# A change to a kernel

A Trainium2 kernel in raw Bass. Each change is traced through the code before it is run; then its result is given, and at the end why.

## The inputs

From the reference program:

~~~python
D_MODEL = 1024
BATCH = 1
SEQ = 1024
DEPTH = 1
CTX_LEN = 256
GRID_W = 64
MIX_WIDTH = D_MODEL
HY_WIDTH = MIX_WIDTH // 2
HG_WIDTH = MIX_WIDTH - HY_WIDTH
HG_HEADS = 4
HG_HEAD_DIM = HG_WIDTH // HG_HEADS
HY_ORDER = 2
HY_SHORT = 3
HY_BANDS = 16
HY_POS_DIM = 2 * HY_BANDS + 1
HY_FILTER_HIDDEN = 64
HY_DECAY_TARGET = 1e-2
HY_FAST_DECAY = 0.3
HY_SLOW_DECAY = 1.5
HY_WINDOW_SHIFT = 0.05
CHUNK = 64
N_EXPERTS = 16
CAPACITY_FACTOR = 2
EXPERT_FF = 2 * D_MODEL
IN_COLS = 3 * HY_WIDTH + 5 * HG_WIDTH
EPS = 1e-6
DEPTH_2 = 2
MIX_W = D_MODEL
FOURIER_W = MIX_W // 4
FOURIER_GROUPS = 4
FOURIER_GD = FOURIER_W // FOURIER_GROUPS
POOL_W = MIX_W // 4
POOL_WINDOWS = (2, 4, 8, 16)
POOL_GD = POOL_W // len(POOL_WINDOWS)
ATTN_W = MIX_W - FOURIER_W - POOL_W
QK_DIM = 64
V_DIM = 2 * QK_DIM
N_HEADS = ATTN_W // V_DIM
QK_W = N_HEADS * 2 * QK_DIM
Q_BLOCK = 128
ROPE_THETA = 10000.0
A_OFF = 0
B_OFF = A_OFF + FOURIER_W
Q_OFF = B_OFF + POOL_W
K_OFF = Q_OFF + QK_W
def setup_inputs(seed=0):
    out = dict(first_inputs(seed))
    for name, value in second_inputs(seed + 1).items():
        if name != "x":
            out[name + "_2"] = value
    return out
def setup_inputs(seed=0):
    import zlib
    import numpy as np
    out = dict(_drawn_inputs(seed))
    spreads = {}
    factors = {'ctx': 8.0,
     'c_ctx': 8.0,
     'hy_conv_b': 5.138,
     'hy_pos_b1': 3.801,
     'hy_freq1': 8.0,
     'hy_pos_b2': 3.218,
     'hy_freq2': 8.0,
     'hy_norm_g': 5.101,
     'hg_lb': 5.534,
     'hg_norm_g': 7.145,
     'norm2_g': 4.88,
     'ctx_2': 2.706,
     'norm_g_2': 4.217,
     'qk_norm_g_2': 8.0,
     'lam_vecs_2': 8.0,
     'subln_g_2': 7.177}
    for name, (base, spread) in spreads.items():
        noise = np.random.default_rng([zlib.crc32(name.encode()), seed]).standard_normal(out[name].shape)
        drawn = base * np.exp(spread * noise) if base else spread * noise
        out[name] = jnp.asarray(drawn.astype(out[name].dtype))
    for name, factor in factors.items():
        out[name] = (out[name] * factor).astype(out[name].dtype)
    return out
~~~

## The kernel

This version passes the check below. Parts that the changes do not touch are left out, as marked.

~~~python
import math
from contextlib import ExitStack, contextmanager
import concourse.bass as bass
import numpy as np
from concourse import mybir
F32 = mybir.dt.float32
F32R = mybir.dt.float32r
BF16 = mybir.dt.bfloat16
U32 = mybir.dt.uint32
ALU = mybir.AluOpType
ACT = mybir.ActivationFunctionType
AX = mybir.AxisListType.X
P = 128
D = 1024
KD = D // P
SEQ = 1024
# ... lines 17 to 21 left out
GRID = 64
# ... lines 23 to 41 left out
        self.sem, self.n = sem, 0
# ... lines 43 to 48 left out
        self.sem, self.base = sem, 0
    def at(self, k):
        return self.base + 16 * k
    def close(self, k):
        self.base += 16 * k
class Core:
# ... lines 55 to 58 left out
        self.dve = Chain(self.sem("dve_step_done"))
        self.act = Chain(self.sem("act_step_done"))
        self.pool = Chain(self.sem("pool_step_done"))
        self.load = [Lane(self.sem(f"load_done_{i}")) for i in range(12)]
# ... lines 63 to 66 left out
    def stored(self, eng, lanes):
        for lane in lanes:
            eng.wait_ge(lane.sem, lane.at(0))
# ... lines 70 to 76 left out
        self.core, self.nc, self.name = core, core.nc, name
# ... lines 78 to 82 left out
    def sb(self, name, shape, dt=F32):
        return self.stack.enter_context(self.nc.sbuf_tensor(f"{self.name}_{name}", shape, dt))
# ... lines 85 to 88 left out
        core = self.core
# ... lines 90 to 97 left out
        core = self.core
        mine, core.used_sems = core.used_sems, []
# ... lines 100 to 143 left out
        raw = [st.sb(f"raw{i}", [P, KD, BANK]) for i in range(RING)]
# ... lines 145 to 271 left out
        self.core, self.nc = core, core.nc
        self.jobs = [("col", g) for g in self.COLS] + [("row", g) for g in self.ROWS] + [("late", i) for i in range(LATE_EARLY)]
        self.N, self.NC, self.NR = len(self.jobs), len(self.COLS), len(self.ROWS)
        self.raw = [st.sb(f"vec{i}", [P, KD // 2, BANK]) for i in range(self.SLOTS)]
# ... lines 276 to 300 left out
        for to, g in self.bias_of:
# ... lines 302 to 349 left out
        core, c0 = self.core, 4 * self.COLS[0]
# ... lines 351 to 385 left out
    def close(self):
        for r in range(2):
            self.kept[r].close((self.N - self.NC) // 2)
# ... lines 389 to 391 left out
        self.core, self.nc = core, core.nc
# ... lines 393 to 430 left out
class LateMods:
    RING, ROWS, N = 3, 4, len(LATE)
    def __init__(self, core, st):
        self.core, self.nc = core, core.nc
        self.raw = [st.sb(f"raw{i}", [P, KD, BANK]) for i in range(self.RING)]
# ... lines 436 to 438 left out
        self.lane, self.kept = core.load[9:9 + self.RING], core.hstore[0:self.ROWS]
    def load(self, sp, j):
        if j >= self.RING:
            sp.wait_ge(self.done, j - self.RING + 1)
        sp.dma_start(self.raw[j % self.RING][:, :, :], late_weights(self.core, LATE_EARLY + j, 0, KD)
                     ).then_inc(self.lane[j % self.RING].sem, 16)
    def products(self, pe, j, k0=0, k1=KD):
        if k0 == 0:
            if j >= 2:
                pe.wait_ge(self.copied, j - 1)
            pe.wait_ge(self.lane[j % self.RING].sem, self.lane[j % self.RING].at(j // self.RING + 1))
# ... lines 450 to 465 left out
    def close(self):
        for r in range(self.RING):
            self.lane[r].close(len(range(r, self.N - LATE_EARLY, self.RING)))
        for r in range(self.ROWS):
            self.kept[r].close(len(range(r, self.N - LATE_EARLY, self.ROWS)))
def stage_front(core, name, segs, order, groups, rope=None, space=None, late=None, given=None, follow=False, mod=None,
# ... lines 472 to 498 left out
    with Stage(core, name) as st:
# ... lines 500 to 557 left out
        def x_loaded(eng, t):
            lane, count = x_lane(t)
            eng.wait_ge(lane.sem, lane.at(count))
# ... lines 561 to 571 left out
        with st.block() as block:
# ... lines 573 to 701 left out
            def _(act):
# ... lines 703 to 719 left out
                def modulate(t):
# ... lines 721 to 724 left out
                    for k in range(4):
                        last = nc.scalar.activation(whole[t % 2][:, k, :], bank[4 + 2 * (t % 2)][:, k * P:(k + 1) * P],
                                                    ACT.Identity, bias=sh[:, k:k + 1], scale=sc[:, k:k + 1])
# ... lines 728 to 987 left out
                        for j in range(sums.NC, sums.NC + sums.NR):
                            if i == sums.last_job(j) + 1:
                                sums.add_bias(dve, j)
                    a, b = rope_at(i - 1), rope_at(i - 2)
                    if a is not None:
                        total(a)
                    if b is not None:
                        rotate(b)
                    if 0 <= i < N and i == final[jobs[i][0]] and jobs[i][0] + 1 < G:
                        for k in range(KD):
                            split_low(jobs[i][0] + 1, k)
        for j in range(RX):
            core.load[j].close(len(range(j, n, RX)) - (1 if ahead and j < 2 else 0))
        for j in range(2 if ahead else 0):
            core.load[8 + j].close(1)
        if late is not None:
            core.load[10].close(3)
        for j in range(KP):
            core.load[RX + j].close(G)
        if vectors:
            sums.close()
        for j in range(RS):
            core.hstore[j].close(len(range(j, len(plain), RS)))
        for j in range(2 if R else 0):
            core.hstore[RS + j].close(stores_of(j, R))
        if space:
            for j in range(2):
                core.store[j].close(NT // 2)
HY_RAW, HY_EARLY = 2, 3
class HyenaStart:
    def __init__(self, core):
        win, wave, w_in, skip = core.filter_in
        rest = win[:, :, :].rearrange("p j c -> p (j c)")
        self.raw = [rest[:, i * SEQ:(i + 1) * SEQ] for i in range(HY_RAW)]
        self.fold = [[rest[:, HY_RAW * SEQ + (2 * i + s) * (SEQ // 2):HY_RAW * SEQ + (2 * i + s + 1) * (SEQ // 2)]
# ... lines 1023 to 1034 stand in the diff
    step(nc.vector.scalar_tensor_tensor(m[:, :, 1:GRID], r[:, :, 0:GRID - 1], w[0], m[:, :, 1:GRID], ALU.mult, ALU.add))
    return nc.vector.scalar_tensor_tensor(m[:, :, 0:GRID - 1], r[:, :, 1:GRID], w[2], m[:, :, 0:GRID - 1], ALU.mult, ALU.add)
def hyena_fold(core, n, tile, natural):
    half = SEQ // 2
    add, sub = core.hyena_start.fold[n % 2]
    lo, hi = tile[:, 1:half], tile[:, SEQ - 1:half:-1] if natural else tile[:, half + 1:SEQ]
    core.nc.gpsimd.tensor_copy(add[:, 0:1], tile[:, half:half + 1])
    core.nc.gpsimd.tensor_copy(sub[:, 0:1], tile[:, 0:1])
    core.nc.gpsimd.tensor_tensor(add[:, 1:half], lo, hi, ALU.add)
    return core.nc.gpsimd.tensor_tensor(sub[:, 1:half], lo, hi, ALU.subtract)
def stage_filter(core, name="filter"):
    nc, io = core.nc, core.io
    HF = NT // 2
    RS = 6
    with Stage(core, name) as st:
        st.sb("inputs", [P, KD * BANK + 4 * D])
        win, wave, w_in, skip = core.filter_in
        tab = [st.sb("cos", [P, NT, SEQ // 2]), st.sb("sin", [P, NT, SEQ // 2])]
        wave_high, hs = st.sb("wave_high", [P, SEQ], F32R), st.sb("hs", [P, SEQ], F32R)
        w_fold = st.sb("w_fold", [P, 2, 2, HY])
        w_high, w_low = (st.sb(k, [P, 2, 2, HY], F32R) for k in ("w_high", "w_low"))
        lag0 = st.sb("lag0", [P, 2])
        fold = [[st.sb(f"sum{o}", [P, NT, HY]), st.sb(f"dif{o}", [P, NT, HY])] for o in range(2)]
        whole, first = [st.sb(f"abs{i}", [P, 2, HY]) for i in range(2)], [st.sb(f"first{i}", [P, HY]) for i in range(2)]
        acc = [st.sb(f"acc{o}", [P, HY]) for o in range(2)]
        eo = [[st.sb(f"{c}{i}", [P, HY]) for i in range(2)] for c in ("even", "odd")]
        gain = [st.sb(f"gain{o}", [P, HY]) for o in range(2)]
        ones = st.sb("ones", [P, P])
        out = [st.sb(f"out{i}", [P, HY]) for i in range(RS)]
        bank = st.banks(8)
        windows, tables, high, split, wfold, whigh, wsplit, taps, windowed, summed, normed, gains, spec, scaled, \
            final, ones_set, absd = (st.sem(k) for k in (
                "windows", "tables", "wave_high", "wave_split", "w_fold", "w_high", "w_split", "taps",
                "windowed", "summed", "normed", "gains", "spec", "scaled", "final", "ones", "abs"))
        core.hyena_start = start = HyenaStart(core)
        conv_done = st.sem("conv")
        pairs = [(o, f, s) for o in range(2) for f in range(HF) for s in range(2)]
        NPAIR = len(pairs) // 2
        with st.block() as block:
            @block.sync
            def _(sp):
# ... lines 1076 to 1079 left out
                for i, (o, f, s) in enumerate(pairs):
                    if i == NPAIR + 1:
                        sp.wait_ge(windowed, 2 * NT)
                        sp.wait_ge(wsplit, 2)
                        for c in range(HY_RAW):
# ... lines 1085 to 1156 left out
            def _(pool):
                core.pool(pool, nc.gpsimd.memset(ones[:, :], 1.0))
                nc.gpsimd.memset(w_low[HFF:P, :, :, :].bitcast(F32), 0.0).then_inc(ones_set, 1)
                for i, (o, f, s) in enumerate(pairs):
# ... lines 1161 to 1168 left out
                    if i in (NPAIR + 5, NPAIR + 6):
                        c = i - NPAIR - 5
                        pool.wait_ge(conv_done, c + 1)
                        hyena_fold(core, c, start.mix[c], True)
            @block.vector
            def _(dve):
# ... lines 1175 to 1249 left out
                for i in range(NPAIR, 2 * NPAIR):
                    scale(i)
                    c = {NPAIR + 2: 0, NPAIR + 3: 1, NPAIR + 6: 2}.get(i)
                    if c is not None:
                        lane = core.load[c % HY_RAW]
                        dve.wait_ge(lane.sem, lane.at(c // HY_RAW + 1))
                        short_conv(core, step, c, start.mix[c]).then_inc(conv_done, 1)
        for j in range(RS):
            core.hstore[j].close(len(range(j, 2 * len(pairs), RS)))
        for j in range(HY_RAW):
            core.load[j].close(len(range(j, HY_EARLY, HY_RAW)))
        core.load[8].close(2)
        core.load[9].close(4)
        core.load[10].close(2)
        core.load[11].close(1)
class HgrnHead:
    def __init__(self, region):
        TL = NT + NC_
        at = [0]
        def take(n):
            at[0] += n
            return region[:, at[0] - n:at[0]]
        tiles = lambda ap: ap.rearrange("p (t c) -> p t c", c=P)
        self.z = [take(TL * P) for d in range(2)]
        self.f = [tiles(z) for z in self.z]
        self.gates = tiles(take(TL * P))
        self.x_flat = take(2 * TL * P)
        self.x = [tiles(self.x_flat[:, d * TL * P:(d + 1) * TL * P]) for d in range(2)]
        self.carry = tiles(take(TL * P))
        self.kx_flat = take(2 * TL * P)
        self.kx = [tiles(self.kx_flat[:, d * TL * P:(d + 1) * TL * P]) for d in range(2)]
        self.k1 = tiles(take(NT * P))
        self.ksum = tiles(take(NT * P))
        self.q = take(NT * P)
        self.kh_flat = [take(TL * P) for d in range(2)]
        self.kh = [tiles(k) for k in self.kh_flat]
        self.whole1, self.last1 = take(TL), take(TL)
        self.dec = [take(TL) for d in range(2)]
        self.rest = region[:, at[0]:]
def stage_hyena(core, name="hyena"):
# ... lines 1290 to 1302 stand in the diff
            return forward[:, at[0] - n:at[0]]
        fwd = [take(4 * TH).rearrange("p (j k) -> p j k", k=TH) for s in range(2)]
        spec = [take(4 * HY).rearrange("p (q c) -> p q c", c=HY) for f in range(RSP)]
        u = [take(4 * HY).rearrange("p (j c) -> p j c", c=HY) for s in range(2)]
        wide = [take(4 * HY) for f in range(2)]
        head = core.hgrn_head = HgrnHead(forward)
        inv = [st.sb("inv_add", [P, FT, TH]), st.sb("inv_sub", [P, FT, TH])]
        fs = start.fold
        G = [st.sb("p", [P, 2 * FT + 1, HY]), st.sb("q", [P, 2 * FT + 1, HY])]
        term = [[st.sb(f"term{i}{j}", [P, HY]) for j in range(4)] for i in range(2)]
        copied = start.spare
        sm, df = term[0][0], term[0][1]
        ones = st.sb("ones", [P, P])
        bank = st.banks(8)
        hg_gates, hg_f, hg_q, hg_log_f, hg_log_k, hg_x, hg_kx, hg_carried, zeroed = (st.sem(k) for k in (
            "hg_sigmoid", "hg_f", "hg_q", "hg_log_f", "hg_log_k", "hg_x", "hg_kx", "hg_carried", "zeroed"))
        (table, lohi, folded, last_folded, turned, u_ready, odd_done, spectrum, half_copied, parted, released, p_ready, q_ready,
         p_summed, p_paired, q_paired, q_last, back, b_copied, used, sided, y_done, squared, ssq, ones_set) = (
             st.sem(k) for k in (
                 "table", "lohi", "folded", "last_folded", "turned", "u_ready", "odd_done", "spectrum", "half_copied", "parted",
                 "released", "p_ready", "q_ready", "p_summed", "p_paired", "q_paired", "q_last", "back", "b_copied",
                 "used", "sided", "y_done", "squared", "ssq", "ones"))
# ... lines 1325 to 1331 stand in the diff
        def unit(n):
            o, i = divmod(n, UN)
            f, s = divmod(i, 2)
            b = ring[o][i % 3]
            return o, f, s, bank[b], bank[b + 1]
        def result(n):
            o, c = divmod(n, CH)
            b = (ring[o][2], ring[o][0], ring[o][1], turning[o])[c]
            return bank[b], bank[b + 1]
        def spectrum_rows(o, s, f):
            return core.spectra[o, s].rearrange("(m f p) c -> f p m c", m=2, p=P)[f]
        def sides(i):
            return [wide[i % 2][:, r * SEQ:(r + 1) * SEQ].rearrange("p (r c) -> p r c", c=GRID) for r in range(2)]
        with st.block() as block:
            @block.sync
            def _(sp):
                tables = {4: ("t_fwd_sub", fwd[1], fwd_table[1]), 6: ("t_inv_add", inv[0], table), 7: ("t_inv_sub", inv[1], table)}
                load_hyena_raw(core, sp, HY_EARLY)
                sp.dma_start(fwd[0], io["t_fwd_add"].rearrange("(j p) k -> p j k", p=P)).then_inc(fwd_table[0], 16)
                for i in range(HY_EARLY + 1, 3 * CH):
                    if i in tables:
                        src, dst, loaded = tables[i]
                        sp.dma_start(dst if i == 4 else dst[:, :, :], io[src].rearrange("(j p) k -> p j k", p=P)
                                     ).then_inc(loaded, 16)
                    if i - RAW >= HY_EARLY:
                        sp.wait_ge(used, i - RAW - HY_EARLY + 1)
                    load_hyena_raw(core, sp, i)
                sp.wait_ge(spectrum, 2 * UN)
                for d in range(2):
                    row = (16 + 4 * d) * P
                    sp.dma_start(head.z[d], core.proj_t[row:row + P, :]).then_inc(core.load[8 + d].sem, 16)
                sp.wait_ge(used, 3 * CH - HY_EARLY)
                sp.dma_start(head.q, core.proj_t[12 * P:13 * P, 0:SEQ]).then_inc(core.load[10].sem, 16)
            @block.gpsimd
            def _(pool):
                core.stored(pool, core.hstore[0:6])
                nc.gpsimd.memset(ones[:, :], 1.0).then_inc(ones_set, 1)
                for o in range(2):
                    for c in range(CH):
# ... lines 1371 to 1373 left out
                        if n >= HY_EARLY:
                            pool.wait_ge(lohi, n + 1 - HY_EARLY)
                        pool.wait_ge(turned, 2 * (n - 1))
                        hyena_fold(core, n, mix[c], o == 0).then_inc(folded, 1)
                    for f in range(FT):
                        F, Q = o * FT + f, o * (FT - 1) + f
# ... lines 1380 to 1389 left out
                        if f == FT - 1:
# ... lines 1391 to 1401 left out
            def _(act):
# ... lines 1403 to 1417 left out
                    act.wait_ge(hg_x, 1)
                    act.wait_ge(zeroed, 2)
                    nc.scalar.activation(head.last1, head.f[1][:, :, P - 1], ACT.Ln)
                    nc.scalar.activation(head.gates[:, :, 0:1], head.carry[:, :, 0:1], ACT.Copy)
                    nc.scalar.activation(head.gates[:, :, 1:P], head.f[1][:, :, 0:P - 1], ACT.Ln).then_inc(hg_log_f, 1)
                def head_carried(act):
                    act.wait_ge(hg_kx, 2)
                    act.wait_ge(hg_x, 2)
                    nc.scalar.activation(head.dec[0], head.x[0][:, :, P - 1], ACT.Exp)
                    nc.scalar.activation(head.kh[0], head.kh[0], ACT.Exp)
                    nc.scalar.activation(head.dec[1], head.whole1, ACT.Exp, scale=-1.0)
                    nc.scalar.activation(head.kh[1], head.kx[1], ACT.Exp).then_inc(hg_carried, 1)
                def place_u(m):
                    c = m % CH
                    for s in range(2):
                        act.wait_ge(turned, 2 * m + s + 1)
                        nc.scalar.activation(u[s][:, :, c * P:(c + 1) * P],
                                             bank[turning[m // CH] + s][:, :].rearrange("p (j c) -> p j c", c=P),
                                             ACT.Copy).then_inc(u_ready, 1)
                def load_spectrum(F):
                    o, f = divmod(F, FT)
                    if F >= RSP:
                        act.wait_ge(q_ready, F - RSP + 1)
                    for s in range(2):
                        act.dma_start(spec[F % RSP][:, 2 * s:2 * s + 2, :], spectrum_rows(o, s, f)
                                      ).then_inc(core.load[4 + F % RSP].sem, 16)
                def copy_half(n):
                    o, f, s, even, odd = unit(n)
                    act.wait_ge(odd_done, n + 1)
                    if n >= 2:
                        act.wait_ge(parted, n - 1)
                    nc.scalar.activation(copied[n % 2], odd[:, :], ACT.Copy).then_inc(half_copied, 1)
                def side_term(i, r):
                    w0, b0 = AT_A["hy_conv_w"], AT_A["hy_conv_b"]
                    if r == 0:
                        lane, count = raw_lane(i)
# ... lines 1454 to 1463 stand in the diff
                    if r == 2:
                        last.then_inc(sided, 1)
                def side_terms(i):
                    for r in range(3):
                        side_term(i, r)
                def copy_result(n):
                    o, c = divmod(n, CH)
                    act.wait_ge(back, n + 1)
                    act.wait_ge(parted, UN * (o + 1))
                    if c >= 2:
                        act.wait_ge(y_done if o else lohi, c - 1 if o else CH - HY_EARLY + c - 1)
                    nc.scalar.activation(copied[n % 2], result(n)[1][:, :], ACT.Copy).then_inc(b_copied, 1)
                def square(c):
                    act.wait_ge(y_done, c + 1)
                    core.act(act, nc.scalar.activation(mix[CH + c][:, :], mix[2 * CH + c][:, :], ACT.Square))
                    nc.scalar.activation(mix[c][:, :], mix[2 * CH + c][:, :], ACT.Copy,
                                         scale=core.col_a[:, AT_A["hy_norm_g"] + c:AT_A["hy_norm_g"] + c + 1]
# ... lines 1481 to 1488 stand in the diff
                        place_u(1)
                        core.stored(act, core.hstore[0:6])
                        for F in range(RSP):
                            load_spectrum(F)
                        place_u(2)
                        place_u(3)
                    for f in range(FT):
                        for s in range(2):
                            if o and f == 0:
                                act.wait_ge(lohi, CH - HY_EARLY + CH - 1 + s)
                            copy_half(UN * o + 2 * f + s)
                            for i, r in SIDES.get((o, 2 * f + s), []):
                                side_term(i, r)
                        if f and FT * o + f + 1 < 2 * FT:
                            load_spectrum(FT * o + f + 1)
                    if o == 0:
                        load_spectrum(FT + 1)
                        copy_result(0)
                        side_terms(8)
                        copy_result(1)
# ... lines 1509 to 1518 stand in the diff
                        copy_result(CH)
                        head_forward_logs(act)
                        copy_result(CH + 1)
                        square(0)
                        head_backward_logs(act)
                        copy_result(CH + 2)
                        square(1)
                        copy_result(CH + 3)
                        square(2)
                        square(3)
                        head_carried(act)
                for c in range(CH):
                    act.wait_ge(core.hstore[c].sem, core.hstore[c].at(1))
            @block.tensor
            def _(pe):
                def turn(n):
                    if n == 2 * CH - 1:
                        pe.wait_ge(last_folded, 1)
                    elif n >= 2:
                        pe.wait_ge(folded, n - 1)
                    if n == CH:
                        pe.wait_ge(lohi, CH - HY_EARLY + 1)
                    for s in range(2):
                        if 2 * n + s >= 2:
                            pe.wait_ge(u_ready, 2 * n + s - 1)
                        for j in range(4):
                            at = j // 2 + 2 * P * (j % 2)
                            last = nc.tensor.transpose(bank[turning[n // CH] + s][:, j * P:(j + 1) * P],
                                                       fs[n % 2][s][:, at:at + 2 * P - 1:2], core.ident[:, :])
                        last.then_inc(turned, 1)
                def forward(n, c0, c1):
                    o, f, s, even, odd = unit(n)
                    i, w = n % UN, slice(c0 * P, c1 * P)
                    if i >= 3:
                        pe.wait_ge(released, n - 2)
                    elif o:
                        pe.wait_ge(lohi, CH - HY_EARLY + i + 2)
                    pe.wait_ge(u_ready, 2 * (CH * o + c1))
                    if n < 2:
                        pe.wait_ge(fwd_table[s], 16)
                    for half, to in ((1, odd), (0, even)):
                        more = half == 0 and s == 0
                        for k in range(2):
                            j = 2 * half + k
                            last = nc.tensor.matmul(to[:, w], fwd[s][:, j, f * P:(f + 1) * P], u[s][:, j, w],
                                                    start=(k == 0), stop=(k == 1 and not more))
                        if more:
                            last = nc.tensor.matmul(to[:, w], ones[0:1, :], u[1][0:1, 0, w], start=False, stop=True)
                        if c1 == CH:
                            last.then_inc(spectrum if half == 0 else odd_done, 1)
                def back_term(n, f, r, h):
                    o, c = divmod(n, CH)
                    a, b, e = slots(o, f)
                    return nc.tensor.matmul(result(n)[r][:, h * HB:(h + 1) * HB], G[r][:, b if h else e, c * P:(c + 1) * P],
                                            inv[r][:, f, h * HB:(h + 1) * HB], start=(f == 0), stop=(f == FT - 1))
                def edge(n, f):
                    o, c = divmod(n, CH)
                    nc.tensor.matmul(result(n)[1][:, 0:1], G[0][:, slots(o, f)[2], c * P:(c + 1) * P], ones[:, 0:1],
                                     start=False, stop=False)
                def first_half(n, f):
                    o = n // CH
                    pe.wait_ge(p_paired, FT * o + f + 1)
                    back_term(n, f, 0, 0)
                    if f < FT - 1:
                        pe.wait_ge(q_paired, (FT - 1) * o + f + 1)
                    else:
                        pe.wait_ge(q_last, o + 1)
                        edge(n, f)
                    back_term(n, f, 1, 0)
                    if f < FT - 1:
                        edge(n, f)
                def second_half(n):
                    for r in range(2):
                        for f in range(FT):
# ... lines 1593 to 1602 stand in the diff
                            pe.wait_ge(released, UN * o + 8)
                            for f in range(FT - 1):
                                first_half(n, f)
                        first_half(n, FT - 1)
                        second_half(n)
                        if o == 0 and c == 2:
                            turn(CH)
                def square_sums(c):
                    pe.wait_ge(squared, c + 1)
                    for t in range(NT):
                        last = nc.tensor.matmul(bank[0][:, NT * c + t:NT * c + t + 1], mix[CH + c][:, t * P:(t + 1) * P],
                                                ones[:, 0:1], start=True, stop=True)
                    return last
                for c in range(3):
                    turn(c)
                pe.wait_ge(ones_set, 1)
                for o in range(2):
                    forward(o * UN, 0, 3)
                    turn(o * CH + 3)
                    forward(o * UN, 3, CH)
                    for i in range(1, UN):
                        forward(o * UN + i, 0, CH)
                    if o == 0:
                        pe.wait_ge(table, 32)
                    inverse(o)
                    if o == 0:
                        turn(CH + 1)
                        turn(CH + 2)
                for c in range(CH):
                    last = square_sums(c)
                last.then_inc(ssq, 1)
            @block.vector
            def _(dve):
                step = lambda ins: core.dve(dve, ins)
                def conv(i):
                    lane, count = raw_lane(i)
                    dve.wait_ge(lane.sem, lane.at(count))
                    short_conv(core, step, i, mix[i]).then_inc(used, 1)
                    dve.wait_ge(used, i - HY_EARLY + 1)
                def conv_with_sides(i):
                    m = mix[i].rearrange("p (r c) -> p r c", c=GRID)
                    before, behind = sides(i)
                    dve.wait_ge(sided, i - HELPED[0] + 1)
                    step(nc.vector.tensor_tensor(m[:, :, 1:GRID], before[:, :, 0:GRID - 1], m[:, :, 1:GRID], ALU.add))
                    nc.vector.tensor_tensor(m[:, :, 0:GRID - 1], behind[:, :, 1:GRID], m[:, :, 0:GRID - 1], ALU.add
                                            ).then_inc(used, 1)
                    dve.wait_ge(used, i - HY_EARLY + 1)
# ... lines 1650 to 1657 left out
                def sum_products(o, f):
                    n, F = UN * o + 2 * f, o * FT + f
                    a, b, e = slots(o, f)
                    lane, t = core.load[4 + F % RSP], term[F % 2]
                    c_, c1_, d_, d1_ = (spec[F % RSP][:, i, :] for i in range(4))
                    u_, v1_ = part(n)
                    dve.wait_ge(lane.sem, lane.at(2 * (F // RSP + 1)))
# ... lines 1665 to 1669 left out
                    nc.vector.tensor_tensor(t[3][:, :], v1_, d1_, ALU.mult).then_inc(released, 1)
                def difference_products(o, f):
                    n, F = UN * o + 2 * f + 1, o * FT + f
                    a, b, e = slots(o, f)
                    t = term[F % 2]
                    c_, c1_, d_, d1_ = (spec[F % RSP][:, i, :] for i in range(4))
# ... lines 1676 to 1680 left out
                    last = f == FT - 1
# ... lines 1682 to 1686 left out
                    if last:
                        dve.wait_ge(q_paired, (FT - 1) * (o + 1))
# ... lines 1689 to 1691 left out
                    dve.sem_inc(released, 1)
# ... lines 1693 to 1696 left out
                def finish(n):
                    o, c = divmod(n, CH)
                    a, b = result(n)[0], copied[n % 2]
                    x = mix[(o + 1) * CH + c]
                    to = x if o else mix[c]
# ... lines 1702 to 1715 left out
                    else:
                        dve.wait_ge(lohi, CH - HY_EARLY + c + 1)
                def head_keys():
                    for d in range(2):
                        dve.wait_ge(hg_gates, d + 1)
                        nc.vector.tensor_scalar(head.z[d], head.z[d], core.lb[:, 1, d * 4:d * 4 + 1], core.lb[:, 0, d * 4:d * 4 + 1],
                                                ALU.mult, ALU.add).then_inc(hg_f, 1)
                    dve.wait_ge(hg_f, 2)
                    step(nc.vector.tensor_scalar(head.k1, head.f[1][:, 0:NT, :], -1.0, 1.0, ALU.mult, ALU.add))
                    step(nc.vector.scalar_tensor_tensor(head.ksum, head.f[0][:, 0:NT, :], 1.0, head.k1, ALU.subtract, ALU.subtract))
                def head_sums(d):
                    flat = lambda ap: ap.rearrange("p t c -> p (t c)")
                    dve.wait_ge(hg_log_f, d + 1)
                    if d == 0:
                        dve.wait_ge(zeroed, 2)
                    scan = nc.vector.tensor_tensor_scan(flat(head.x[d]), flat(head.carry), flat(head.gates), 0.0,
                                                        ALU.mult, ALU.subtract if d else ALU.add)
                    if d:
                        step(scan)
                        scan = nc.vector.tensor_tensor(head.whole1, head.x[1][:, :, P - 1], head.last1, ALU.subtract)
                    scan.then_inc(hg_x, 1)
                    dve.wait_ge(hg_x, d + 1)
                    dve.wait_ge(hg_log_k, d + 1)
                    kx = nc.vector.scalar_tensor_tensor(head.kx[d], head.kx[d], -100.0, head.x[d], ALU.max, ALU.subtract)
                    if d:
                        kx.then_inc(hg_kx, 1)
                    else:
                        step(kx)
                        nc.vector.tensor_tensor(head.kh[0], head.x[0][:, :, P - 1:P].to_broadcast([P, NT + NC_, P]), head.kx[0],
                                                ALU.add).then_inc(hg_kx, 1)
                def last_fold():
                    n = 2 * CH - 1
                    half, tile = SEQ // 2, mix[CH - 1]
                    add, sub = fs[n % 2]
                    dve.wait_ge(turned, 2 * (n - 1))
                    nc.vector.tensor_copy(add[:, 0:1], tile[:, half:half + 1])
                    nc.vector.tensor_copy(sub[:, 0:1], tile[:, 0:1])
                    nc.vector.tensor_tensor(add[:, 1:half], tile[:, 1:half], tile[:, half + 1:SEQ], ALU.add)
                    nc.vector.tensor_tensor(sub[:, 1:half], tile[:, 1:half], tile[:, half + 1:SEQ], ALU.subtract
                                            ).then_inc(last_folded, 1)
# ... lines 1756 to 1782 stand in the diff
                finish(CH + 1)
                finish(CH + 2)
                finish(CH + 3)
                head_sums(1)
# ... lines 1787 to 1793 stand in the diff
            core.load[8 + j].close(1)
        for j in range(CH):
            core.hstore[j].close(1)
def stage_hgrn(core, name="hgrn"):
    nc, io = core.nc, core.io
    H, TL = HG_HEADS, NT + NC_
    ORDER = [[NT + c for c in range(NC_)] + list(range(NT)), [NT + c for c in reversed(range(NC_))] + list(reversed(range(NT)))]
    STEPS = TL - 1
    SB = 4
    NSB = -(-2 * STEPS // SB)
    RIDERS = {(0, 1): (None, 0), (1, 0): (0, 1), (1, 1): (1, 2), (2, 0): (2, 3), (2, 1): (3, 4), (3, 0): (4, None)}
    UT = NT // 2
    NP = 2 * LEVELS
    NB = 2
    with Stage(core, name) as st:
        v = st.sb("v", [P, TL, BANK])
        mask = st.sb("mask", [P, 4 * NB, P])
        S = [[st.sb(f"s{d}{i}", [P, NT, P]) for d in range(2)] for i in range(2)]
        R = [st.sb("r0", [P, NP, UT, P])]
        head = core.hgrn_head
        st.sb("head", [P, 8 * SEQ + 16 * HY])
        sides = lambda ap: ap.rearrange("p (d t c) -> p d t c", d=2, c=P)
        z, gates, carry = head.z, head.gates, head.carry
        X, KX = sides(head.x_flat), sides(head.kx_flat)
        k1, ksum, kh, whole1, last1 = head.k1, [head.ksum], head.kh, head.whole1, head.last1
        q_ = [head.q.rearrange("p (t c) -> p t c", c=P)]
        s0, ob = head.rest[:, 0:P], [head.rest[:, (1 + i) * P:(2 + i) * P] for i in range(2)]
        dec = [head.dec, [st.sb(f"dec{d}", [P, TL])[:, :] for d in range(2)]]
        ksum.append(st.sb("ksum1", [P, NT, P])[:, :, :])
        q_.append(st.sb("q1", [P, NT, P])[:, :, :])
        R.append(st.sb("r1", [P, NP, UT, P]))
        qh = [[st.sb(f"qh{d}{i}", [P, NT, P]) for d in range(2)] for i in range(2)]
        kt = [st.sb(f"kt{i}", [P, SB, P]) for i in range(2)]
        masked = [st.sb(f"masked{i}", [P, 4, P]) for i in range(4)]
        ob += [st.sb(f"ob{i}", [P, P])[:, :] for i in range(2, 4)]
        bank = st.banks(8)
# ... lines 1830 to 1835 left out
        core.out_first = dead[:, 0:BANK].rearrange("p (h c) -> p h c", c=P), dead[:, BANK:2 * BANK]
# ... lines 1837 to 1857 left out
        with st.block() as block:
            @block.sync
            def _(sp):
                def load_z(h):
                    for d in range(2):
# ... lines 1863 to 1866 left out
                        sp.dma_start(z[d][:, :], core.proj_t[row:row + P, :]).then_inc(core.load[d].sem, 16)
                def load_q(h):
# ... lines 1869 to 1872 left out
                    sp.dma_start(q_[h % 2][:, :, :], core.proj_t[row:row + P, 0:SEQ].rearrange("p (t c) -> p t c", c=P)
# ... lines 1874 to 1893 left out
            def _(act):
                def forget_gates(h, d):
# ... lines 1896 to 1901 left out
                    nc.scalar.activation(z[d][:, :], z[d][:, :], ACT.Identity, bias=core.lb[:, 0, c:c + 1],
# ... lines 1903 to 2242 left out
def stage_mix_norm(core, raw, yo, hT, logits, name="mixout"):
# ... lines 2244 to 2247 left out
    with Stage(core, name) as st:
# ... lines 2249 to 2270 left out
        with st.block() as block:
# ... lines 2272 to 2316 left out
            def _(act):
# ... lines 2318 to 2344 left out
                def modulate(t):
                    act.wait_ge(xturned, 2 * t + 1)
                    for k in range(4):
                        last = nc.scalar.activation(hT[:, k, t * P:(t + 1) * P], bank[5][:, k * P:(k + 1) * P],
                                                    ACT.Identity, bias=sh[:, k:k + 1], scale=sc[:, k:k + 1])
# ... lines 2350 to 2519 left out
def stage_router(core, scores, raw, late, name="router"):
# ... lines 2521 to 2632 left out
def stage_moe(core, raw, yo, follow, name="moe"):
    nc, io = core.nc, core.io
    RW, RP = len(raw), 3
    with Stage(core, name) as st:
# ... lines 2637 to 2650 left out
        core.last_scatter = last_scatter
# ... lines 2652 to 2657 left out
        with st.block() as block:
# ... lines 2659 to 2772 left out
            def _(act):
# ... lines 2774 to 2782 left out
                def modulate(e):
                    if e:
                        act.wait_ge(xplaced, 2 * e)
                    for half in range(2):
                        act.wait_ge(xturn, 2 * e + half + 1)
                        for k in range(4 * half, 4 * half + 4):
                            last = nc.scalar.activation(xw[:, k, :], bank[4 + half][:, (k % 4) * P:(k % 4 + 1) * P],
                                                        ACT.Identity, bias=sh[:, k:k + 1], scale=sc[:, k:k + 1])
# ... lines 2791 to 2868 left out
def stage_attend(core, l, tiles_q, y_att, ahead, name):
# ... lines 2870 to 2887 left out
    with Stage(core, name) as st:
# ... lines 2889 to 2902 left out
        with st.block() as block:
            @block.sync
            def _(sp):
                def load_head(h):
                    if h >= 2:
                        sp.wait_ge(scored, 2 * (h - 1) * nq)
                    for m in range(2):
                        lane = core.load[2 + 2 * (h % 2) + m]
                        for dst, src in ((q_parts, core.q_parts), (k_high, core.k_high), (k_low, core.k_low)):
                            sp.dma_start(dst[h % 2][:, m, :].bitcast(F32), src[2 * h + m, :, :]).then_inc(lane.sem, 16)
                core.stored(sp, core.hstore[0:8])
                sp.dma_start(lv[:, :, :], io["lam_vecs_2"][l].partition_broadcast(P)).then_inc(vectors, 16)
                for h in range(HEADS2):
# ... lines 2916 to 2922 left out
                    if h == 1:
                        for dst, src, lane in ahead:
                            sp.dma_start(dst, src).then_inc(core.load[lane].sem, 16)
            @block.tensor
            def _(pe):
                def score(i, m):
                    h, t, k0, k1 = items[i]
                    hb, tok = h % 2, slice(t * P, (t + 1) * P)
                    if i % nq == 0:
                        lane = core.load[2 + 2 * hb + m]
                        pe.wait_ge(lane.sem, lane.at(3 * (h // 2 + 1)))
# ... lines 2934 to 3021 left out
            def _(dve):
# ... lines 3023 to 3026 left out
                def mix(i):
# ... lines 3028 to 3042 left out
                for i in range(steps + 1):
# ... lines 3044 to 3056 left out
                    if 2 <= i <= N + 1:
                        mix(i - 2)
# ... lines 3059 to 3070 left out
def stage_mix2(core, l, segs, a, tab, y_att, y_mix, raw, name):
# ... lines 3072 to 3076 left out
    with Stage(core, name) as st:
        eo = [st.sb(f"eo{i}", [P, 2, BANK]) for i in range(2)]
        tabc = [st.sb(f"tabc{i}", [P, NC_, CTX]) for i in range(2)]
        F = [[st.sb(f"f{cs}{c}", [P, W]) for c in range(2)] for cs in range(2)]
# ... lines 3081 to 3433 left out
    core = Core(nc, io, tap)
    with core.stack:
        core.ident = core.keep("ident", [P, P])
        core.col_a, core.col_b = core.keep("col_a", [P, N_A]), core.keep("col_b", [P, N_B])
        core.col_c = core.keep("col_c", [HFF, 4])
        core.lb = core.keep("lb", [P, 2, 8])
        core.mod1 = core.keep("mod1", [P, 48, 2])
        core.mod2 = [core.keep(f"mod2_{l}", [P, 24, 2]) for l in range(2)]
        core.sc = [core.keep(f"sc{i}", [P, 8]) for i in range(7)]
        core.eps, core.silu = core.keep("eps", [P, 1]), core.keep("silu", [P, 32])
        core.hy_rms, core.hy_rstd = core.keep("hy_rms", [P, NT]), core.keep("hy_rstd", [P, NT])
        core.moe_idx, core.moe_gate = core.keep("moe_idx", [P, E], U32), core.keep("moe_gate", [P, E])
        core.mod_rows = [core.dram("mod_rows1", [2, 48 * P]), core.dram("mod_rows2", [2, 24 * P]),
                         core.dram("mod_rows3", [2, 24 * P])]
# ... lines 3448 to 3452 left out
    core.hy_wave = core.dram("hy_wave", [HFF, SEQ])
    with Stage(core, "first") as st:
        raw, x = st.sb("raw", [P, KD, BANK]), [st.sb(f"x{i}", [P, D]) for i in range(4)]
# ... lines 3456 to 3462 left out
def run_first_projection(core, given):
    io = core.io
    win, (wave, w0, w1, skips) = given
    core.filter_in = win, wave, [w[:, :].rearrange("p (s c) -> p s c", s=2) for w in (w0, w1)], [
        skips[:, o * HY:(o + 1) * HY] for o in range(2)]
# ... lines 3468 to 3477 left out
    core.proj_t = core.dram("proj_t", [24 * P, TOK])
    core.vg = core.dram("vg", [TOK, 2 * BANK])
# ... lines 3480 to 3485 left out
    for src, dst, ctx in ((0, 0, False), (1, 1, False), (2, 2, False), (3, 3, False), (5, 4, True), (6, 5, True)):
        js = []
        for s in range(4):
            row = (dst * 4 + s) * P
            for t0, n in ((0, 512), (512, 512)) + (((SEQ, CTX),) if ctx else ()):
                js.append(("ch", s, t0, n, core.proj_t[row:row + P, t0:t0 + n]))
# ... lines 3492 to 3496 left out
    core.spectra = core.dram("spectra", [2, 2, SEQ, HY])
    stage_filter(core)
def run_hyena(core, out):
    core.mix_t = core.dram("mix_t", [D, SEQ])
    stage_hyena(core)
def run_hgrn(core, out):
    core.hg_o = core.dram("hg_o", [SEQ, HG_HEADS * P])
    stage_hgrn(core)
def run_moe(core, out):
    core.x1 = core.dram("x1", [SEQ, D])
    core.xn2 = core.dram("xn2", [SEQ, D])
    core.scattered = core.sem("moe_scattered")
    core.shared = Stage(core, "shared")
    with Stage(core, "first_head") as sf:
        core.head_parts = [sf.sb(k, [P, 2, TOK], F32R) for k in ("q", "k_high", "k_low")]
        core.head_v = sf.sb("v", [P, NT + NC_, P])
    core.z = core.shared.sb("z", [P, ZN])
    with Stage(core, "moe_w") as sw:
        raw = [core.z[:, ZN - KD * BANK:ZN], core.z[:, 0:KD * BANK], sw.sb("raw2", [P, KD * BANK])]
# ... lines 3516 to 3540 left out
        self.raw = raw[0][:, :].rearrange("p (k n) -> p k n", n=BANK)
# ... lines 3542 to 3557 left out
def run_second_front(core, l, space=None, given=None, ahead=None, mod=None):
# ... lines 3559 to 3561 left out
        core.x2 = core.dram("x2", [SEQ, D])
        core.x3, core.ctx3 = core.dram("x3", [SEQ, D]), core.dram("ctx3", [CTX, D])
        core.a_tok, core.b_t = core.dram("a_tok", [TOK, 256]), core.dram("b_t", [256, TOK])
        core.v_tok = core.dram("v_tok", [TOK, BANK])
        core.q_parts, core.k_high, core.k_low = (core.dram(k, [2 * HEADS2, P, TOK]) for k in ("q_parts", "k_high", "k_low"))
        core.gate_t = core.dram("gate_t", [D, TOK])
# ... lines 3568 to 3594 left out
        run_second_front(core, l, given=(front_raw, [core.z[:, i * D:(i + 1) * D] for i in range(4)]), ahead=tile, mod=mod)
# ... lines 3596 to 3611 left out
        raw = [front_raw[:, 4 * i:4 * i + 4, :] for i in range(2)]
# ... lines 3613 to 3632 left out
def tables():
# ... lines 3634 to 3671 left out
    rows, cols = np.arange(SEQ) // GRID, np.arange(SEQ) % GRID
# ... lines 3673 to 3703 left out
~~~

## The check

Each version is built for the chip and then run in the instruction-level simulator with its race detector on. The run must end, and the outputs must be finite and agree with the reference within bounds. A version can fail by a data race, a semaphore race, a deadlock, NaN or inf, wrong values, a read of memory that it has not written, or a refusal by the build. The simulator fills memory that was never written with NaN and refuses most reads of bytes that still belong to an earlier tile.

## Change 1, to the kernel above

~~~diff
--- before.py
+++ after.py
@@ -1023,12 +1023,17 @@
                       for s in range(2)] for i in range(2)]
         self.mix = [wave[:, :]] + [w[:, :, :].rearrange("p s c -> p (s c)") for w in w_in]
         self.spare = skip
+        self.extra = None
+def hyena_raw(core, i):
+    start = core.hyena_start
+    j = i % HY_RAW if i < HY_EARLY else (1, 0, 2)[(i - HY_EARLY) % 3]
+    return (start.raw[0], start.raw[1], start.extra)[j], core.load[j]
 def load_hyena_raw(core, sp, i):
-    sp.dma_start(core.hyena_start.raw[i % HY_RAW], core.proj_t[i * P:(i + 1) * P, 0:SEQ]
-                 ).then_inc(core.load[i % HY_RAW].sem, 16)
+    raw, lane = hyena_raw(core, i)
+    sp.dma_start(raw, core.proj_t[i * P:(i + 1) * P, 0:SEQ]).then_inc(lane.sem, 16)
 def short_conv(core, step, i, to):
     w0, b0 = AT_A["hy_conv_w"], AT_A["hy_conv_b"]
-    nc, raw = core.nc, core.hyena_start.raw[i % HY_RAW]
+    nc, raw = core.nc, hyena_raw(core, i)[0]
     w = [core.col_a[:, w0 + 12 * j + i:w0 + 12 * j + i + 1] for j in range(3)]
     r, m = raw.rearrange("p (r c) -> p r c", c=GRID), to.rearrange("p (r c) -> p r c", c=GRID)
     step(nc.vector.tensor_scalar(to, raw, w[1], core.col_a[:, b0 + i:b0 + i + 1], ALU.mult, ALU.add))
@@ -1290,13 +1295,14 @@
     nc, io = core.nc, core.io
     CH, TH = HY // P, SEQ // 2
     HB, FT, UN = BANK // 2, TH // P, 2 * TH // P
-    RAW, RSP = HY_RAW, 2
+    RAW, RSP = 3, 2
     HELPED = range(CH + 2, 3 * CH)
     with Stage(core, name) as st:
         start = core.hyena_start
         st.sb("started", [P, KD * BANK + 4 * D])
         mix = start.mix + [st.sb(f"mix{i}", [P, SEQ])[:, :] for i in range(HY_EARLY, 3 * CH)]
         forward = st.sb("forward", [P, 8 * SEQ + 16 * HY])
+        start.extra = st.sb("raw2", [P, SEQ])[:, :]
         at = [0]
         def take(n):
             at[0] += n
@@ -1325,7 +1331,7 @@
         fwd_table = [st.sem("table_add"), st.sem("table_sub")]
         ring, turning = [(2, 4, 6), (2, 4, 0)], (0, 6)
         def raw_lane(i):
-            return core.load[i % RAW], i // RAW + 1 - len(range(i % RAW, HY_EARLY, RAW))
+            return hyena_raw(core, i)[1], (i - HY_EARLY) // RAW + 1
         def slots(o, f):
             a = [[0, 1, 2, 3, 8], [8, 0, 1, 2, 3]][o]
             return a[f], 4 + f, a[4] if f == 0 else a[f - 1]
@@ -1454,10 +1460,10 @@
                         act.wait_ge(lane.sem, lane.at(count))
                         if i - 2 in HELPED:
                             act.wait_ge(used, i - 2 - HY_EARLY + 1)
-                        nc.scalar.activation(mix[i], core.hyena_start.raw[i % RAW], ACT.Identity,
+                        nc.scalar.activation(mix[i], hyena_raw(core, i)[0], ACT.Identity,
                                              scale=core.col_a[:, w0 + 12 + i:w0 + 12 + i + 1], bias=core.col_a[:, b0 + i:b0 + i + 1])
                         return
-                    raw = core.hyena_start.raw[i % RAW].rearrange("p (r c) -> p r c", c=GRID)
+                    raw = hyena_raw(core, i)[0].rearrange("p (r c) -> p r c", c=GRID)
                     j = 2 * (r - 1)
                     last = nc.scalar.activation(sides(i)[r - 1], raw, ACT.Copy,
                                                 scale=core.col_a[:, w0 + 12 * j + i:w0 + 12 * j + i + 1])
@@ -1481,8 +1487,7 @@
                                          ).then_inc(squared, 1)
                     act.wait_ge(squared, c + 1)
                     act.dma_start(core.mix_t[c * P:(c + 1) * P, :], mix[c][:, :]).then_inc(core.hstore[c].sem, 16)
-                SIDES = {(0, 1): [(6, 0)], (0, 2): [(6, 1)], (0, 3): [(6, 2)], (0, 4): [(7, 0)], (0, 5): [(7, 1)], (0, 6): [(7, 2)],
-                         (1, 0): [(11, 0)], (1, 1): [(11, 1)], (1, 2): [(11, 2)]}
+                SIDES = {(0, 1): [(6, 0)], (0, 2): [(6, 1)], (0, 3): [(6, 2)], (0, 4): [(7, 0)], (0, 5): [(7, 1)], (0, 6): [(7, 2)]}
                 for o in range(2):
                     if o == 0:
                         place_u(0)
@@ -1509,10 +1514,11 @@
                         side_terms(9)
                         copy_result(2)
                         place_u(CH)
+                        side_terms(10)
                         copy_result(3)
                         place_u(CH + 1)
                         place_u(CH + 2)
-                        side_terms(10)
+                        side_terms(11)
                         place_u(CH + 3)
                     else:
                         head_gates(act)
@@ -1593,10 +1599,16 @@
                             last = back_term(n, f, r, 1)
                     last.then_inc(back, 1)
                 def inverse(o):
-                    for c in (0, 1, 3):
-                        pe.wait_ge(u_ready if c == 3 else released, 2 * CH * (o + 1) if c == 3 else UN * o + 6 + c)
-                        for f in range(FT - 1):
-                            first_half(CH * o + c, f)
+                    pe.wait_ge(u_ready, 2 * CH * (o + 1))
+                    pe.wait_ge(released, UN * o + 6)
+                    for f in range(FT - 2):
+                        first_half(CH * o, f)
+                        first_half(CH * o + 3, f)
+                    pe.wait_ge(released, UN * o + 7)
+                    for f in range(FT - 2):
+                        first_half(CH * o + 1, f)
+                    for c in (0, 3, 1):
+                        first_half(CH * o + c, FT - 2)
                     for c in range(CH):
                         n = CH * o + c
                         if c == 2:
@@ -1756,27 +1768,25 @@
                 for i in range(HY_EARLY, CH):
                     conv(i)
                     dve.sem_inc(lohi, 1)
-                for i in range(CH, HELPED[0]):
-                    conv(i)
+                conv(CH)
                 for f in range(FT):
                     sum_products(0, f)
                     difference_products(0, f)
+                conv(CH + 1)
                 conv_with_sides(6)
+                conv_with_sides(7)
                 finish(0)
-                conv_with_sides(7)
+                conv_with_sides(8)
                 finish(1)
-                conv_with_sides(8)
+                conv_with_sides(9)
                 finish(2)
+                conv_with_sides(10)
                 finish(3)
                 last_fold()
-                conv_with_sides(9)
+                conv_with_sides(11)
                 for f in range(FT):
                     sum_products(1, f)
-                    if f == 0:
-                        conv_with_sides(10)
                     difference_products(1, f)
-                    if f == 0:
-                        conv_with_sides(11)
                 head_keys()
                 finish(CH)
                 head_sums(0)
@@ -1787,7 +1797,7 @@
                 dve.wait_ge(ssq, 1)
                 nc.vector.tensor_reduce(core.hy_rms[:, :], bank[0][:, 0:NT * CH].rearrange("p (c t) -> p t c", t=NT), AX, ALU.add)
         for j in range(RAW):
-            core.load[j].close(3 * CH // RAW - len(range(j, HY_EARLY, RAW)))
+            core.load[j].close((3 * CH - HY_EARLY) // RAW)
         for j in range(RSP):
             core.load[4 + j].close(2 * 2 * FT // RSP)
         for j in range(3):
~~~

### Trace

1. Hunks in order.
   - `hyena_raw` maps i to a raw buffer and a lane, and `load_hyena_raw` and `short_conv` use it. `start.extra` is new.
   - `stage_hyena` sets `RAW = 3` and allocates `raw2` ([P, 1024], 4 KiB) after `forward`.
   - `raw_lane` gets a new count, and `side_term` reads through `hyena_raw`.
   - `SIDES` loses the (1, x) entries. On ACT, `side_terms(10)` moves before `copy_result(3)`, and `side_terms(11)` comes after `place_u(CH + 2)`.
   - `inverse` reorders the first halves for c = 0, 3, 1.
   - The DVE convolutions move, and the closing count of `core.load[0..2]` changes.

2. Mapping, with HY = 512, so CH = 4, FT = 4, UN = 8. For i = 0, 1, 2 the slots are 0, 1, 0, which equals the filter stage's unchanged `core.load[c % HY_RAW]`, count `c // HY_RAW + 1`. For i = 3..11 the slots are 1, 0, 2, 1, 0, 2, 1, 0, 2. `raw_lane` counts are 1 for 3..5, 2 for 6..8, 3 for 9..11. Each lane carries three loads here, and `(3 * CH - HY_EARLY) // RAW` is 3. The filter closes lane 0 by 2 and lane 1 by 1, so the bases agree. Other printed lanes in this stage are 4, 5, 8, 9 and 10, so lane 2 is free.

3. Does a load overwrite a raw tile still being read? Loads 3 and 4 reuse slots 1 and 0, last read by filter convolutions 1 and 2 in the stage before. Load 5 goes to the new tile. From i = 6, `sp.wait_ge(used, i - RAW - HY_EARLY + 1)` gives used ≥ 1 for load 6, 2 for 7, 3 for 8, 6 for 11. DVE increments `used` in the order 3, 4, 5, ..., 11, so load 6 follows conv(3), load 8 follows conv(5), and load 11 follows convolution 8, each the previous reader of that slot. The ACT reads are covered because `conv_with_sides` first waits `sided`. The same wait keeps a second load off a lane until the first was waited for.

4. Is `sided` still in order? ACT issues 6 and 7 in `SIDES`, then 8, 9, 10, 11, and DVE waits 1..6 in that order. The `wide[i % 2]` halves are reused behind `used >= i - 2 - HY_EARLY + 1`, which is convolution i-2.

5. Can the new order deadlock?
   - During the products, side 7 needs load 7, thus used ≥ 2, which conv(4) gave before the loop.
   - Load 8 needs conv(5), now after the loop; its first consumer is `side_terms(8)` after `copy_result(0)`, and DVE reaches conv(5) without it.
   - Side 10 needs used ≥ 6 (convolution 8). DVE reaches that after finish(0), with side 8 already issued on ACT.
   - `place_u(4)` before it needs turn(4), whose lohi ≥ 2 comes from finish(0). Its fold needs lohi ≥ 2 as well.
   - finish(2) needs `copy_result(2)`, earlier on ACT. Convolution 10 then needs side 10, and finish(3) needs `copy_result(3)`, which waits lohi ≥ 3, set by finish(1).
   - Side 11 needs used ≥ 7 (convolution 9), before finish(2). It sits behind `place_u(6)`, which needs turn(6), folded ≥ 5, hence fold 6 and finish(2).
   - `last_fold` needs turned ≥ 12, which turn(5) gives after u_ready ≥ 10 at most, from `place_u(4)`. turn(7) needs `last_folded`, and `place_u(7)` stands after side 11.
   
   No cycle appears.

6. Are products read before they exist? finish(0) and finish(1) read mix[4] and mix[5], and both convolutions precede them. finish(2) and finish(3) read mix[6] and mix[7], both before finish(0). mix[8..11] are complete before `sum_products(1, f)`, so the second-order finishes are served.

7. The `inverse` banks. For o = 0, result 0 uses banks 6/7 (unit 5, released ≥ 6), result 3 uses 0/1 (turns, u_ready ≥ 8), result 1 uses 2/3 (unit 6, released ≥ 7). Each wait precedes its first write. For o = 1, result 0 uses 0/1, also unit 5, and result 3 uses 6/7 with u_ready ≥ 16. `first_half` keeps its own `p_paired` and `q_paired` waits. Each c sees f = 0, 1, then 2, then 3 in the loop, and c = 2 still does 0..2 there after released ≥ 8. Is interleaving accumulation groups harmful? The Trainium skill's PSUM page says a starting matmul clears written bits over its own bank and quadrants. Groups 0, 3 and 1 have different banks, and the right half starts only in `second_half`, when the left half is finished. The sums survive.

8. The head region aliases `forward`: `head.q` begins at column 12288, inside `wide[0]`. Its load waits `used >= 9`, all nine convolutions of this stage, and convolution 11 now runs earlier than before, so nothing loosens.

9. The addresses. `forward` begins after 32 + 36 = 68 KiB and `raw2` lies behind it, so `forward` does not move against hgrn's `head`. Later tiles shift by 4 KiB: `inv` 136–152, `G` 152–188, `term` 188–204, `ones` 204–204.5. The filter's `out` tiles sit at about 188.5–200.5 KiB and may still be being stored. `term[0][0]` and `term[0][1]` now overlap them, where before they ended at 188. Can DVE write these too early? Any unit is complete only after u_ready ≥ 8, so after `place_u(2)` and `place_u(3)`, which follow `core.stored(act, core.hstore[0:6])`. That orders every product, whatever the hidden `part` writes. The `ones` memset moves clear of `out`.

10. Space. The stage is 204.5 KiB = 209408 bytes. The printed kept tiles: ident 512, lb 64, mod1 384, mod2 384, sc 224, eps 4, silu 128, rms and rstd 64, moe 128, col_c 16, together 1908, giving 211316. The SBUF page gives about 208 KiB usable, leaving about 1,500 bytes for `col_a`, `col_b` and any kept tile in the hidden lines. N_A and N_B are not printed, so the exact total cannot be formed. Printed `col_a` uses (36 + 12 + 4 columns) are small, but the margin stays the main doubt.

11. Legality: the raw view `st.sb(...)[:, :]` has the same shape and dtype as the old slices. In the filter stage, `extra` is None but j is only 0 or 1 there, so it is never used as an operand.

12. Weighed: no race, cycle or miscount follows from the printed lines. The riskiest new access is the write of `term` over the filter's `out`, closed by the stored-wait behind u_ready ≥ 8. The remaining exposure is a build refusal for SBUF space, which the visible bytes do not establish. The forecast is a pass.

Verdict before the run: it passes the check (chance of passing: 80 in 100).

### Result

The version passed the check. It also gave the right result on a Trainium2 chip.

## Why change 1 passed

A near version failed with a data race:

~~~text
RaceCondition: Single-core race (core 0)
WRITE(hgrn_ksum1) without proper synchronization with prior op READ(hyena_forward) that updates store_done_hw_0 to 336, but this WRITE only waited on store_done_hw_0 >= 320. The prior op is SDMA packets on HWDGE queue of SP (qSPDynamicHW) engines 0,1,2,3,4,5,6,7,8,9,10,11,12,13,14,15 (#223 on engine 0).
Prior Instruction I-5970 :  SP DMACopy wait:S[stage_110_hgrn_o_copied]>=1 out=[dt.float32@hg_o_set:[[512, 128], [1, 128]]] in=[dt.float32@hyena_forward_set+16040:[[16384, 128], [1, 128]]] queue=qSPDynamicHW mode=Copy oob_is_err=True cce_op=AluOpType.bypass single_packet=False ant_dge_precooked=True  update:S[store_done_hw_0]+=16
[cut]
~~~

From that version to this one:

~~~diff
--- before.py
+++ after.py
@@ -1301,7 +1301,7 @@
         start = core.hyena_start
         st.sb("started", [P, KD * BANK + 4 * D])
-        start.extra = st.sb("raw2", [P, SEQ])[:, :]
         mix = start.mix + [st.sb(f"mix{i}", [P, SEQ])[:, :] for i in range(HY_EARLY, 3 * CH)]
         forward = st.sb("forward", [P, 8 * SEQ + 16 * HY])
+        start.extra = st.sb("raw2", [P, SEQ])[:, :]
         at = [0]
         def take(n):
~~~

The easiest break was placement. `HgrnHead(forward)` carves tiles out of hyena's `forward`, and `stage_hgrn` only reserves that region with `st.sb("head", [P, 8 * SEQ + 16 * HY])`, which must lie on the same bytes. In this version `start.extra = st.sb("raw2", [P, SEQ])[:, :]` stands after `forward`, so `forward` keeps its start at 32 + 36 = 68 KiB past the stage base.

The near version allocated `raw2` first, pushing `forward` 4 KiB up while hgrn's `head` stayed. The message's `hyena_forward_set+16040` is `ob[0]`: the `take` calls end at column 15912, and `s0` uses 128 more. `ksum1` comes after `head` and two `dec` tiles of 40 bytes each. If `head` starts at 68 KiB (likely; `LEVELS` is not printed), it ends at 135168 bytes and `ksum1` covers about 135248 to 139344. The shifted `ob[0]` covers 137888 to 138400, inside `ksum1`; unshifted it covers 133792 to 134304, inside `head`. So a write of `hgrn_ksum1` met a store still reading `ob[0]`, with 320 waited for and 336 needed. The deciding rule, that the two regions must coincide, comes from the code; the message confirms it.

Loads and waits with three raw tiles also agree.

The trace in hindsight. The forecast was right. Step 9 decided it: `raw2` lies behind `forward`, so `forward` does not move against hgrn's `head`, the very property the near version lost. Recounted: slots 1, 0, 2; used values 1, 2, 3 and 6; 1908 bytes of printed kept tiles; about 1,500 bytes left. Step 9 rested on the left-out wait in `part`; the products also follow the lane wait in `sum_products`, whose `load_spectrum` is issued on ACT after `core.stored(act, core.hstore[0:6])`. It did not check that hgrn's `head` starts at 68 KiB, which needs the unprinted `LEVELS`. Step 3 did not ask what filter tile lay under `raw2`. The build settles step 10's space doubt.

To carry over. When a new SBUF tile is added to a stage whose region a later stage reuses through a placeholder allocation, check that it stands after that region, or that the placeholder moves by the same bytes.
